# A change to a kernel

A Trainium2 kernel in raw Bass. Each change is traced through the code before it is run; then its result is given, and at the end why.

## The inputs

From the reference program:

~~~python
D_MODEL = 1024
BATCH = 1
SEQ = 512
DEPTH = 2
D_MIX = D_MODEL
MLA_HEADS = 4
MLA_NOPE = 128
MLA_ROPE = 64
MLA_V = 128
MLA_Q_RANK = 256
MLA_KV_RANK = 128
MLA_WIDTH = MLA_HEADS * MLA_V
ROPE_BASE = 10000.0
Q_BLOCK = 128
RWKV_WIDTH = D_MIX - MLA_WIDTH
RWKV_HEAD = 64
RWKV_HEADS = RWKV_WIDTH // RWKV_HEAD
DECAY_LORA = 64
AAA_LORA = 64
GATE_LORA = 128
GN_EPS = 64e-5
D_FF = 2816
CONV_W = 3
EPS = 1e-6
MLA_SIZES = (MLA_Q_RANK, MLA_KV_RANK, MLA_ROPE)
RWKV_SIZES = (RWKV_WIDTH, RWKV_WIDTH, RWKV_WIDTH, DECAY_LORA, DECAY_LORA, AAA_LORA, AAA_LORA, GATE_LORA)
MLA_IN = MLA_Q_RANK + MLA_KV_RANK + MLA_ROPE
RWKV_IN = 3 * RWKV_WIDTH + 2 * DECAY_LORA + 2 * AAA_LORA + GATE_LORA
D_IN = MLA_IN + RWKV_IN
kernel_name = 'hybrid_mla_rwkv7_convffn_adaln_encoder'
~~~

The reference program's inputs, by name, type and shape:

~~~text
x: float32 [1, 512, 1024]
c: float32 [1, 1024]
positions: int32 [1, 512]
ada_w: float32 [2, 1024, 6144]
ada_b: float32 [2, 6144]
w_in: float32 [2, 1024, 2368]
mla_q_norm: float32 [2, 256]
mla_w_uq: float32 [2, 256, 768]
mla_kv_norm: float32 [2, 128]
mla_w_ukv: float32 [2, 128, 1024]
mla_out_norm: float32 [2, 512]
rwkv_mu: float32 [2, 2, 1920]
rwkv_w0: float32 [2, 2, 512]
rwkv_w2: float32 [2, 2, 64, 512]
rwkv_a0: float32 [2, 2, 512]
rwkv_a2: float32 [2, 2, 64, 512]
rwkv_g2: float32 [2, 128, 512]
rwkv_k_k: float32 [2, 512]
rwkv_k_a: float32 [2, 512]
rwkv_r_k: float32 [2, 8, 64]
rwkv_gn_g: float32 [2, 512]
rwkv_gn_b: float32 [2, 512]
w_out: float32 [2, 1024, 1024]
ffn_w_up: float32 [2, 1024, 5632]
ffn_conv_w: float32 [2, 3, 2816]
ffn_conv_b: float32 [2, 2816]
ffn_w_down: float32 [2, 2816, 1024]
final_norm: float32 [1024]
~~~

## The kernel

This version passes the check below. Parts that the changes do not touch are left out, as marked.

~~~python
import numpy as np
import concourse.bass as bass
from concourse import mybir
from contextlib import ExitStack
F32 = mybir.dt.float32
F32R = mybir.dt.float32r
I32 = mybir.dt.int32
ALU = mybir.AluOpType
ACT = mybir.ActivationFunctionType
AX = mybir.AxisListType
P = 128
DM, SEQ, DEPTH = 1024, 512, 2
# ... lines 13 to 17 left out
RB = RW // P
C = 64
NCH = SEQ // C
# ... lines 21 to 26 left out
NPROJ = 19
NTILE = NPROJ + KD
# ... lines 29 to 47 left out
        self.sem, self.names, self.turn = sem, names, 0
        self.index = {n: i for i, n in enumerate(names)}
        assert len(self.index) == len(names)
    def one(self, name):
        assert self.names[self.turn % len(self.names)] == name, (name, self.names[self.turn % len(self.names)])
        self.turn += 1
        return 1
    def at(self, name, rnd):
        return (rnd + 1) * len(self.names) + (self.index[name] + 1)
    def before(self, name, rnd):
        return rnd * len(self.names) + (self.index[name] + 1)
def trunk(nc, x, c, pos, cst, prm, tiles, mlp, ada, mlaw, lora, out):
    ctx = ExitStack()
    with ctx:
# ... lines 62 to 67 left out
        def steps(name, names):
            return Steps(ctx.enter_context(nc.semaphore(name)), names)
# ... lines 70 to 94 left out
        WORK, WORK_R = two_names("work", 24224)
# ... lines 96 to 104 left out
        at = lambda t, b: t[:, bass.ds(b * SEQ, SEQ)]
# ... lines 106 to 163 left out
        XT = [view(WORK, 10240 + 1024 * p, 2, NCH, C) for p in range(2)]
# ... lines 165 to 210 left out
        spl_a = steps("spl_a", [f"t{k}" for k in range(3)])
        spl_q = steps("spl_q", [f"t{k}" for k in range(3)])
        y_a = steps("y_a", [f"y{k}" for k in range(KD)])
        y_v = steps("y_v", [f"y{k}" for k in range(KD)])
        msp_a = steps("msp_a", ["h0", "h1"])
        msp_q = steps("msp_q", ["l0"])
        msp_v = steps("msp_v", ["l1"])
        act_a = steps("act_a", ["h0", "h1"])
        act_v = steps("act_v", ["l0", "l1"])
        lay_v = steps("lay_v", ["modA", "modA1", "w0h", "kah", "kac", "rkh", "mu01", "muc", "modB", "modB1", "modC"])
        in_a = steps("in_a", ["raw0", "raw1", "raw2", "raw3", "xw", "xa", "txw", "xg", "txg"])
        in_v = steps("in_v", ["xw1", "xw2", "xa1", "xa2", "xg1", "xg2", "sxg"])
        rkv_a = steps("rkv_a", ["r", "k", "v"])
        rkv_v = steps("rkv_v", ["r1", "r2", "k1", "k2", "v1", "v2"])
        sta_p = steps("sta_p", ["s0", "s1", "s2", "perm"] + [f"s{i}" for i in range(3, 7)])
        sta_a = steps("sta_a", ["sq0", "sq1", "sq2", "ln0", "ln1", "rs0", "rs1"] + [n for b in range(RB) for n in (f"sq{3 + b}", f"ln{2 + b}")]
                      + [f"rs{2 + b}" for b in range(RB)])
        sta_v = steps("sta_v", ["kp1", "kp2", "kp3", "kpm0", "kpm1", "qn0", "qn1", "kvn"] + [f"kk{b}" for b in range(4)]
                      + [f"kkn{b}" for b in range(4)])
        att_a = ["qA", "qB", "qp"]
        att_v = ["kA", "kB", "v0", "v1", "rp1", "rp2", "rp3"]
        att_p = ["qA", "qB", "qp", "kA", "kB", "v0", "v1", "perm"]
        for i in range(10):
            if i < 8:
                att_p.append(f"sc{i}")
                att_v += [f"mx{i}", f"nm{i}"]
                att_a.append(f"ex{i}")
            if 1 <= i < 9:
                att_v += [f"rc{i - 1}", f"pn{i - 1}"]
            if i >= 2:
                att_p.append(f"tr{i - 2}")
                att_a.append(f"pt{i - 2}")
            if i in (6, 9):
                att_p.append(f"pv{i // 9}")
            if i in (7, 9):
                att_v.append(f"o{i // 9}")
        att_a, att_v, att_p = steps("att_a", att_a), steps("att_v", att_v), steps("att_p", att_p)
        on_a = steps("on_a", [f"sq{i}" for i in range(4)] + ["ln", "rs"])
        on_p = steps("on_p", [f"s{i}" for i in range(4)])
        on_v = steps("on_v", [f"y{i}" for i in range(4)])
        D2, H2 = range(2), range(2)
        ear_p = steps("ear_p", ["W0", "W1", "A0", "A1"])
        ear_a = steps("ear_a", ["W0", "W1", "l0", "l1", "A0", "A1"])
        pre_a = steps("pre_a", ["Pp0", "Pi0", "Pp1", "Pi1", "f0", "f1"])
        vr_a = steps("vr_a", ["vr"])
        pre_v = steps("pre_v", ["cw0", "cw1"] + [f"{n}{d}" for d in D2 for n in ("z", "zf", "r", "em", "bb", "b")]
                      + [f"{n}{d}" for d in D2 for n in ("kd", "k")])
        bon_v, bon_p = steps("bon_v", ["kbs", "kbr", "bon"]), steps("bon_p", ["BON"])
        tri_p, tri_a = steps("tri_p", ["B0", "B1"]), steps("tri_a", [f"B{d}{e}" for d in D2 for e in D2])
        inv_v = steps("inv_v", ["in", "half", "x1"] + [f"{n}{i}" for i in range(2, 8) for n in "mx"]
                      + ["m8", "t8", "r8", "n8", "x8", "xa", "xb", "m16", "t16", "n160", "n161", "x160", "x161", "join", "out", "d0", "d1"])
        inv_a = steps("inv_a", ["low", "x22", "ra", "rb"])
        lev_p = steps("lev_p", ["X0", "X1", "T0", "T1", "Z0", "Z1"])
        lev_a = steps("lev_a", ["X0", "X1", "D0", "D1", "T0", "T1", "Z0", "Z1"])
        sc_p = steps("sc_p", ["G0", "K0", "G1", "L0", "K1"] + [n for s in range(NCH) for n in ([f"R{s}"] if s else []) + [f"SA{s}"]
                     + ([f"G{s + 2}"] if s < NCH - 2 else []) + (["S0", "L1"] if s == 0 else [f"L{s + 1}", f"S{s}"] if s < NCH - 1 else [])
                     + ([f"K{s + 2}"] if s < NCH - 2 else [])] + ["Y"])
        sc_a = steps("sc_a", ["T0", "R0", "SA0", "T1"] + [n for s in range(1, NCH) for n in [f"R{s}"] + ([f"T{s + 1}"] if s < NCH - 1 else []) + [f"SA{s}"]])
        sc_v = steps("sc_v", ["G0", "G1"] + [n for s in range(NCH - 1) for n in [f"S{s}"] + ([f"G{s + 2}"] if s < NCH - 2 else [])])
# ... lines 270 to 275 stand in the diff
        dnw_p = steps("dnw_p", ["w"])
        down_p = steps("down_p", [f"m{m}" for m in range(KD)])
        passed = {"sp": sem("sp_passed"), "pe": sem("pe_passed"), "dve": sem("dve_passed"), "pool": sem("pool_passed")}
        def settle(eng, name):
            eng.sem_inc(passed[name], 1)
        def credit(eng, mine):
            for s in mine:
                eng.sem_inc(s.sem, len(s.names))
        block = ctx.enter_context(nc.Block())
        @block.sync
        def _(sp):
            sp.dma_start(CACT, c.partition_broadcast(P)).then_inc(c_in, 16)
            for j in range(4):
                sp.dma_start(ADA0[j], ada[j]).then_inc(ada0_in[0], 16)
            sp.dma_start(CST[:, :], cst).then_inc(const_in, 16)
            sp.dma_start(X[:, :].rearrange("p (k t) -> p k t", k=KD), x).then_inc(x_in, 16)
            for j in range(4, 16):
                sp.dma_start(ADA0[j], ada[j]).then_inc(ada0_in[j // 4], 16)
            sp.dma_start(PR[:, :], prm[0]).then_inc(prm_in, 16)
            for s in range(3):
                sp.dma_start(ring[s], tiles[s]).then_inc(ring_in[s], 16)
            sp.dma_start(POS_IN.bitcast(I32), pos.partition_broadcast(P)).then_inc(pos_in, 16)
            def load_tile(l, t):
                sp.wait_ge(tile_done.sem, l * NTILE + t + (3 + 1))
                sp.dma_start(ring[t % 3], tiles[l * NTILE + t + 3]).then_inc(ring_in[t % 3], 16)
            def load_ada(n):
                sp.wait_ge(ada_done.sem, n * 2 + 42)
                settle(sp, "sp")
                for u in range(2):
                    sp.dma_start(ADA[u], ada[n * 2 + (40 + u)]).then_inc(ada_in[u], 16)
            def load_rest(n):
                if n >= 2:
                    sp.wait_ge(ada_done.sem, ada_done.at("a1", 8 + n - 2))
                    settle(sp, "sp")
                for u in range(2):
                    sp.dma_start(ADAX[n % 2][u], ada[16 + 2 * n + u]).then_inc(adax_in[n % 2], 16)
            for l in range(DEPTH):
                if l:
                    sp.wait_ge(up_v.sem, up_v.before("a1", l * (NF // 2)))
                    sp.dma_start(PR[:, :], prm[l]).then_inc(prm_in, 16)
                if l == 0:
                    sp.wait_ge(nrm_v.sem, nrm_v.at(f"l{KD - 1}", 0))
                    for n in range(2):
                        load_rest(n)
                else:
                    load_ada(26)
                for t in range(7):
                    load_tile(l, t)
                    if l == 0 and t >= 5:
                        load_rest(t - 3)
                    if l and t == 5:
                        load_ada(27)
                sp.wait_ge(att_p.sem, att_p.before("v1", l * 2))
                sp.dma_start(MW, mlaw[l, 0]).then_inc(mla_in, 16)
                for b in range(RB):
                    for i in range(3):
                        sp.wait_ge(tile_done.sem, l * NTILE + b * 3 + (7 + i + 4))
                        sp.dma_start(ring[(7 + i) % 3], tiles[l * NTILE + b * 3 + (7 + i + 3)]).then_inc(
# ... lines 334 to 340 left out
                for hp in range(HEADS // 2):
                    if hp:
                        sp.wait_ge(att_p.sem, att_p.before("v1", l * 2 + hp))
                        sp.dma_start(MW, mlaw[l, hp]).then_inc(mla_in, 16)
                    if l == 0 and hp == 0:
# ... lines 346 to 353 left out
                for t in range(NPROJ, NPROJ + 2):
# ... lines 355 to 357 left out
                for t in range(NPROJ + 2, NTILE - 3):
# ... lines 359 to 361 left out
                for t in range(NTILE - 3, NTILE):
# ... lines 363 to 396 left out
            for s in range(3):
                sp.wait_ge(ring_in[s], 16 * (DEPTH * NTILE // 3 + 1))
# ... lines 399 to 405 left out
        def _(pe):
            credit(pe, [tile_done, nrm_p, sta_p, att_p, on_p, ear_p, bon_p, tri_p, lev_p, sc_p, tl_p, up_p, dnw_p, down_p])
# ... lines 408 to 476 left out
                        for e in range(2):
                            m = mi(d, e, c)
                            ins = mm(PS[1 + e][64 * e:64 * e + 32, (d * NCH + c) * 32:(d * NCH + c) * 32 + 32], X0T[32:64, m, :],
                                     XD[32:64, m, :], start=True, stop=True)
                            if d == 1 and c == NCH - 1:
                                own(lev_p, ins, f"Z{e}")
                scan_tokens(it, b, 1)
            pairs = [(d, e) for d in D2 for e in range(2)]
            def corner(t, d, e):
                return t[64 * e:64 * e + 64, d * C:(d + 1) * C]
            def scan_gram(it, s):
                p = it % 2
                if s:
                    pe.wait_ge(sc_v.sem, sc_v.at(f"G{s - 1}", it))
                else:
                    pe.wait_ge(sc_v.sem, sc_v.before(f"G{NCH - 1}", it))
                    pe.wait_ge(pre_v.sem, pre_v.at("k1", it))
                for d in D2:
                    for e in range(2):
                        rows = slice(64 * e, 64 * e + 64)
                        last = mm(PS[3 + e][:, d * P:(d + 1) * P], BK[p][d][rows, s, :, :], ZR[p][d][rows, s, :, :], start=True, stop=True)
                own(sc_p, last, f"G{s}")
            def scan_tokens(it, b, s):
                p = it % 2
                if s:
                    pe.wait_ge(sc_a.sem, sc_a.at(f"T{s - 1}", it))
                else:
                    pe.wait_ge(sc_a.sem, sc_a.before(f"T{NCH - 1}", it))
                    pe.wait_ge(vr_a.sem, vr_a.at("vr", it))
                for d in D2:
                    pe.transpose(PS[7][:, d * P:(d + 1) * P], BK[p][d][:, s, :, :].rearrange("p a t -> p (a t)"), ident)
                o = (V0 + b) * SEQ + C * (s - 1)
                pe.transpose(PS[7][:, 2 * P:3 * P], MIX[:, o:o + P], ident)
                own(sc_p, pe.transpose(PS[7][:, 3 * P:4 * P], VBR[p][:, C * s:C * s + P], ident), f"K{s}")
            def scan_values(it, s):
                pe.wait_ge(sc_v.sem, sc_v.at(f"G{s}", it))
                pe.wait_ge(sc_a.sem, sc_a.at(f"T{s}", it))
                for d, e in pairs:
                    last = mm(corner(PS[0], d, e), GR[s % 3][:, e, d, 0:C], TV[s % 2][:, 1, d, e * C:(e + 1) * C],
                              start=(d == 0), stop=(s == 0), skip_group_check=True)
                own(sc_p, last, f"L{s}")
            def natural(s, d):
                c = s if d == 0 else NCH - 1 - s
                return slice(c * C, (c + 1) * C)
            def scan_state(it, s):
                cur = SM[s % 2]
                pe.wait_ge(sc_v.sem, sc_v.at(f"S{s - 1}", it))
                for d, e in pairs:
                    rows = slice(64 * e, 64 * e + 64)
                    last = mm(corner(PS[0], d, e), ZR[it % 2][d][rows, s, 0, :], cur[rows, d, :], start=False, stop=True, skip_group_check=True)
                own(sc_p, last, f"R{s}")
                for d, e in pairs:
                    rows = slice(64 * e, 64 * e + 64)
                    mm(PS[2][rows, natural(s, d)], cur[rows, d, :], ZR[it % 2][d][rows, s, 1, :], start=False, stop=False, skip_group_check=True)
                if s < NCH - 1:
# ... lines 532 to 537 stand in the diff
                for d, e in pairs:
                    rows = slice(64 * e, 64 * e + 64)
                    last = mm(corner(PS[1], d, e), XT[it % 2][rows, d, s, :], RHS[rows, d, :], start=(s in (0, NCH - 1) and d == 0), stop=True,
                              skip_group_check=True)
                own(sc_p, last, f"SA{s}")
            def scan_update(it, s):
                pe.wait_ge(sc_a.sem, sc_a.at(f"SA{s}", it))
                t = TV[s % 2]
                if s < NCH - 1:
                    for d, e in pairs:
                        last = mm(corner(PS[1][:, 2 * P:3 * P], d, e), t[:, 0, d, e * C:(e + 1) * C], t[:, 1, d, e * C:(e + 1) * C],
                                  start=False, stop=True, skip_group_check=True)
                    own(sc_p, last, f"S{s}")
                if s == 0:
                    pe.wait_ge(tl_a.sem, tl_a.before("y", it))
                for d, e in pairs:
                    last = mm(PS[2][64 * e:64 * e + 64, natural(s, d)], t[:, 1, d, e * C:(e + 1) * C], GR[s % 3][:, e, d, C:2 * C],
                              start=(s == 0 and d == 0), stop=(s == NCH - 1), skip_group_check=True)
                return last
            def tail_centre(it):
                pe.wait_ge(tl_a.sem, tl_a.at("y", it))
                pe.wait_ge(tl_v.sem, tl_v.before("gt", it))
                own(tl_p, mm(PS[5][:, :], centre, YS, start=True, stop=True), "cen")
            def tail_variance(it):
                pe.wait_ge(tl_a.sem, tl_a.at("sq", it))
                own(tl_p, mm(PS[6][:, :], head_ones, YQ, start=True, stop=True), "GV")
            def tail_gate(it, b):
                pe.wait_ge(tl_a.sem, tl_a.at("ln", it))
                own(tl_p, mm(PS[6][:, :], l_rw[:, b, 2, :], mix(XG), start=True, stop=True), "gate")
            def rwkv_round(l, cur, nxt):
                it, new, old = l * RB + cur, l * RB + nxt, l * RB + cur - 1
                scan, build, trail, early = cur >= 0, nxt < RB, cur > 0, nxt + 1 < RB
                for s in range(NCH):
                    if scan:
                        if s:
                            scan_state(it, s)
                        if trail and s == 1:
                            if build:
                                pe.wait_ge(tri_a.sem, tri_a.at("B10", new))
                            tail_centre(old)
                        scan_solve(it, s)
                        if s < NCH - 2:
                            scan_gram(it, s + 2)
                        if 0 < s < NCH - 1:
                            scan_values(it, s + 1)
                        last = scan_update(it, s)
                        if s == 0 and build:
                            rwkv_triangle(new, 1)
                        if s == 0:
                            scan_values(it, 1)
                        if s < NCH - 2:
                            scan_tokens(it, cur, s + 2)
                    if trail and s == 2:
                        if build:
                            pe.wait_ge(tri_a.sem, tri_a.at("B11", new))
# ... lines 593 to 627 left out
            def project(l, t, bank, part):
                pe.wait_ge(spl_q.sem, l * NTILE + t + (1 + 3))
# ... lines 630 to 632 left out
            def out_start(l, m, first, last):
                if first == 0:
                    pe.wait_ge(spl_q.sem, l * NTILE + NPROJ + m + (1 + 3))
                pe.wait_ge(y_v.sem, y_v.at(f"y{last - 1}", l))
                products(NPROJ + m, OUT_BANK[m], yhk, ylk, first, last)
            for l in range(DEPTH):
                norm_sums(2 * l)
                pe.wait_ge(spl_q.sem, l * NTILE + 2 + 3)
# ... lines 641 to 653 left out
                for b in range(RB):
                    for i in range(3):
                        t, bank = 7 + i, 4 + i
                        pe.wait_ge(spl_q.sem, l * NTILE + b * 3 + (t + 1 + 3))
# ... lines 658 to 667 left out
                for hp in range(HEADS // 2):
                    it = l * 2 + hp
# ... lines 670 to 693 left out
                    for i in range(10):
# ... lines 695 to 719 left out
                        if hp and i == 0:
# ... lines 721 to 723 left out
                        if hp and i == 3:
                            rwkv_early(l * RB, 0, 1)
                        if hp and i in (7, 8):
# ... lines 727 to 746 left out
                for m in range(2, KD):
                    pe.wait_ge(spl_q.sem, l * NTILE + NPROJ + m + (1 + 3))
                    if m >= 4:
                        pe.wait_ge(x_ready.sem, x_ready.at(f"x{m - 4}", 2 * l + 1))
                    products(NPROJ + m, OUT_BANK[m % 4], yhk, ylk, 0, KD)
# ... lines 752 to 754 left out
                def up_tile(i, q):
                    pe.wait_ge(up_v.sem, up_v.before(f"a{q}", l * (NF // 2) + i))
                    for half, part in enumerate((msp_q, msp_v)):
# ... lines 758 to 763 left out
                pe.wait_ge(msp_q.sem, msp_q.at("l0", l * NMLP))
# ... lines 765 to 775 left out
                def down_tile(w, q, first, final):
                    for j, part in enumerate((msp_q, msp_v)):
# ... lines 778 to 797 left out
        def _(act):
            credit(act, [pro_a, nrm_a, in_a, rkv_a, sta_a, att_a, on_a, ear_a, pre_a, vr_a, tri_a, inv_a, lev_a, sc_a, tl_a, up_a, spl_a, y_a, msp_a, act_a])
# ... lines 800 to 810 left out
            def split_tile(l, t):
                act.wait_ge(ring_in[t % 3], (l * (NTILE // 3) + (t // 3 + 1)) * 16)
# ... lines 813 to 886 left out
            def diagonal(it, q):
                src = XD[32 * q:32 * q + 32].rearrange("p (d e c) t -> p e d c t", d=2, e=2)[:, 1]
                own(lev_a, F(XT[it % 2][64 + 32 * q:96 + 32 * q, :, :, 32 * q:32 * q + 32], src, ACT.Identity), f"D{q}")
            def level(it, early):
# ... lines 891 to 902 left out
                for e in range(2):
                    act.wait_ge(lev_p.sem, lev_p.at(f"Z{e}", it))
                    rows = slice(64 * e, 64 * e + 32)
                    own(lev_a, F(XT[it % 2][rows, :, :, 32:64], PS[1 + e][rows, :].rearrange("p (d c t) -> p d c t", d=2, c=NCH), ACT.Identity), f"Z{e}")
# ... lines 907 to 987 left out
            for l in range(DEPTH):
# ... lines 989 to 997 left out
                for j in range(4):
                    split_tile(l, j + 2)
                    act.wait_ge(tile_done.sem, l * NTILE + (j + 1 + 3))
# ... lines 1001 to 1006 left out
                for j, name in enumerate(("xw", "xa", "xg")):
                    split_tile(l, j + 6)
                    act.wait_ge(tile_done.sem, l * NTILE + (4 + j + 1 + 3))
# ... lines 1010 to 1022 left out
                for b in range(RB):
                    for i, name in enumerate("rkv"):
                        s = (9 + i) % 3
                        act.wait_ge(ring_in[s], (l * (NTILE // 3) + b + ((9 + i) // 3 + 1)) * 16)
# ... lines 1027 to 1031 left out
                        act.wait_ge(tile_done.sem, l * NTILE + b * 3 + (7 + i + 1 + 3))
# ... lines 1033 to 1037 left out
                for hp in range(HEADS // 2):
                    it = l * 2 + hp
# ... lines 1040 to 1043 left out
                    if hp == 0:
# ... lines 1045 to 1047 left out
                    for i in range(10):
# ... lines 1049 to 1060 left out
                        if hp and i == 1:
                            early_decay(l * RB, 0)
                        if hp and i == 2:
                            early_shift(l * RB)
                        if hp and i == 4:
                            early_rate(l * RB, 0)
                        if hp and i in (5, 6):
                            grown(l * RB, i - 5)
                            shrunk(l * RB, i - 5)
                        if hp and i == 7:
                            for d in D2:
                                factor(l * RB, 0, d)
                        if hp and i == 8:
                            triangle(l * RB, 0)
                        if hp and i == 9:
# ... lines 1076 to 1097 left out
                for t in range(NPROJ + 2, NTILE):
                    if t >= NPROJ + 4:
                        square(2 * l + 1, t - NPROJ - 4)
                    split_tile(l, t)
                def first_half():
                    act.wait_ge(tile_done.sem, (l + 1) * NTILE + 3)
# ... lines 1104 to 1139 left out
        def _(dve):
            credit(dve, [x_ready, ada_done, pro_v, nrm_v, lay_v, in_v, rkv_v, sta_v, att_v, on_v, pre_v, bon_v, inv_v, sc_v, tl_v, up_v, y_v, msp_v, act_v])
# ... lines 1142 to 1159 left out
            def ada_rest(n):
                dve.wait_ge(adax_in[n % 2], (n // 2 + 1) * 32)
                ada_cols(16 + 2 * n, 8 + n, ADAX[n % 2])
# ... lines 1163 to 1199 left out
            def lanes_ready():
                dve.memset(XL[:, :], 0.0).then_inc(lane_v, 1)
                dve.wait_ge(lane_v, 1)
                dve.tensor_copy(XL[:, :].rearrange("p (a x) -> p a x", x=33)[:, :, 0], ones[:, 0:32]).then_inc(lane_v, 1)
                for p in range(2):
                    dve.memset(VBR[p][:, 0:C], 0.0).then_inc(lane_v, 1)
# ... lines 1206 to 1310 left out
            def diagonal(it, q):
                dve.wait_ge(inv_v.sem, inv_v.at("out", it))
                src = XD[32 * q:32 * q + 32].rearrange("p (d e c) t -> p e d c t", d=2, e=2)[:, 0]
                own(inv_v, dve.tensor_copy(XT[it % 2][32 * q:32 * q + 32, :, :, 32 * q:32 * q + 32], src), f"d{q}")
# ... lines 1315 to 1319 left out
                dve.wait_ge(sc_p.sem, sc_p.at(f"S{s}", it))
                own(sc_v, TTT(SM[(s + 1) % 2], PS[1][:, 2 * P:3 * P].rearrange("p (d v) -> p d v", d=2),
                              EM[it % 2][:, :, s].unsqueeze(2).to_broadcast([P, 2, C]), ALU.mult), f"S{s}")
            def tail_norm(it, b):
                dve.wait_ge(tl_p.sem, tl_p.at("gate", it))
                dve.wait_ge(tl_a.sem, tl_a.at("rs", it))
                own(tl_v, STT(YQ, mix(R0 + b), col(PR, b + PRM["gn_g"]), YQ, ALU.mult, ALU.mult), "g1")
                dve.wait_ge(tl_v.sem, tl_v.at("g1", it))
                own(tl_v, STT(YQ, YQ, col(PR, b + PRM["gn_b"]), yk(4 + b), ALU.add, ALU.add), "g2")
                dve.wait_ge(tl_v.sem, tl_v.at("g2", it))
                own(tl_v, TTT(yk(4 + b), YQ, PS[6][:, :], ALU.mult), "gt")
            def y_rest(l, k):
                dve.wait_ge(y_a.sem, y_a.at(f"y{k}", l))
                TTT(ylk(k), yk(k), plain(yhk(k)), ALU.subtract).then_inc(y_v.sem, y_v.one(f"y{k}"))
            def attention_rows(l):
                dve.wait_ge(on_a.sem, on_a.at("rs", l))
                for i in range(4):
                    STT(yk(i), yk(i), PR[:, PRM["out_gain"] + i:PRM["out_gain"] + i + 1], rs[1], ALU.mult, ALU.mult).then_inc(
                        on_v.sem, on_v.one(f"y{i}"))
            def rwkv_round(l, cur, nxt):
                it, new, old = l * RB + cur, l * RB + nxt, l * RB + cur - 1
                scan, build, trail, early = cur >= 0, nxt < RB, cur > 0, nxt + 1 < RB
                for s in range(NCH):
                    if scan and s < NCH - 1:
                        scan_state(it, s)
                    if scan and s < NCH - 2:
                        scan_ring(it, s + 2)
                    if build:
                        if s == 0:
                            inverse_in(new)
                            inverse_half(new)
                        if s == 1:
                            if not scan:
                                attention_rows(l)
                            inverse_8(new, 1, 5)
                        if s == 2:
                            inverse_8(new, 5, 8)
                            inverse_16_first(new)
                        if s == 3:
                            inverse_16_second(new)
                            inverse_16_end(new)
                        if s == 4:
                            bonus_end(new, nxt)
                            inverse_32_first(new)
                        if s == 5:
                            inverse_32_mid(new)
                        if s == 6:
                            inverse_32_second(new)
                        if s == 7:
                            if trail:
                                tail_norm(old, cur - 1)
                            if early:
                                for d in D2:
                                    decay_sum(new + 1, d)
# ... lines 1374 to 1379 stand in the diff
                        if s == 6:
                            y_rest(l, 4)
                            y_rest(l, 5)
                            tail_norm(old, cur - 1)
                            y_rest(l, KD - 2)
                if build:
                    scan_ring(new, 0)
                    if early:
                        if scan:
                            dve.wait_ge(sc_p.sem, sc_p.at("Y", it))
                        queries(new + 1, nxt + 1, 0)
                        removals(new + 1, nxt + 1, 0)
                    for q in range(2):
                        diagonal(new, q)
                    if early:
                        queries(new + 1, nxt + 1, 1)
                        removals(new + 1, nxt + 1, 1)
                    scan_ring(new, 1)
                    if early:
                        for d in D2:
                            keys(new + 1, nxt + 1, d)
                        bonus(new + 1, nxt + 1)
            def norm_rows(n, sc, sh):
                def rest(k):
                    dve.wait_ge(nrm_a.sem, nrm_a.at(f"h{k}", n))
                    STT(hlk(k), hk(k), MOD[:, sh + k:sh + k + 1], plain(hhk(k)), ALU.add, ALU.subtract).then_inc(
                        nrm_v.sem, nrm_v.one(f"l{k}"))
                dve.wait_ge(nrm_a.sem, nrm_a.at("rstd", n))
                for k in range(KD):
                    STT(hk(k), xk(k), MOD[:, sc + k:sc + k + 1], rs[1], ALU.mult, ALU.mult).then_inc(nrm_v.sem, nrm_v.one(f"t{k}"))
                    if k:
                        rest(k - 1)
                rest(KD - 1)
            def rest_mlp(l, u, q):
                dve.wait_ge(msp_a.sem, msp_a.at("h1", l * NMLP + u))
                TTT(MW_L[q][:, 1], MW_IN[q][:, 1], plain(MW_H[q][:, 1]), ALU.subtract).then_inc(msp_v.sem, msp_v.one("l1"))
            def shift(bank, dst, j, s, a, b, rnd):
                STT(dst[:, 1:SEQ], PS[bank][:, 0:SEQ - 1], col(PR, j + PRM["mu0"]), dst[:, 1:SEQ], ALU.mult, ALU.add).then_inc(s.sem, s.one(a))
                dve.wait_ge(s.sem, s.at(a, rnd))
                return STT(dst[:, 0:SEQ - 1], PS[bank][:, 1:SEQ], col(PR, j + PRM["mu1"]), dst[:, 0:SEQ - 1], ALU.mult, ALU.add)
            for l in range(DEPTH):
                dve.wait_ge(prm_in, (l + 1) * 16)
                dve.wait_ge(mod_kept, 8 if l == 0 else l * 24 + 22)
                def lay(ins, name):
                    ins.then_inc(lay_v.sem, lay_v.one(name))
                    dve.wait_ge(lay_v.sem, lay_v.at(name, l))
                pcol = lambda n, w: PR[:, PRM[n]:PRM[n] + w]
                dcol = lambda n, w: DR[:, DRV[n]:DRV[n] + w]
                lay(TTT(MOD[:, 0:16], MODR[:, 0:16], PR[:, 0:16], ALU.add), "modA")
                lay(TSC(MOD[:, 8:16], MOD[:, 8:16], 1.0, None, ALU.add), "modA1")
                lay(TSC(dcol("w0h", 16), pcol("w0", 16), 0.5, None, ALU.mult), "w0h")
                lay(TSC(dcol("ka_h", 4), pcol("k_a", 4), 0.5, None, ALU.mult), "kah")
                lay(TSC(dcol("ka_c", 4), pcol("k_a", 4), -0.5, 1.0, ALU.mult, ALU.add), "kac")
                lay(TSC(dcol("r_kh", 4), pcol("r_k", 4), 0.5, None, ALU.mult), "rkh")
# ... lines 1434 to 1439 left out
                for j, name in enumerate(("xw", "xa", "xg")):
                    dve.wait_ge(in_a.sem, in_a.at(name, l))
                    shift(4 + j, mix((XW, XA, XG)[j]), j, in_v, f"{name}1", f"{name}2", l).then_inc(in_v.sem, in_v.one(f"{name}2"))
                    if l == 0:
                        ada_rest(j)
# ... lines 1445 to 1467 left out
                for b in range(RB):
                    for i, name in enumerate("rkv"):
                        dve.wait_ge(rkv_a.sem, rkv_a.at(name, l * RB + b))
                        shift(4 + i, MIX[:, bass.ds(b * SEQ + 4 * i * SEQ, SEQ)], b * 3 + (3 + i), rkv_v, f"{name}1", f"{name}2",
                              l * RB + b).then_inc(rkv_v.sem, rkv_v.one(f"{name}2"))
                        if i == 1:
                            dve.wait_ge(rkv_v.sem, rkv_v.at("k2", l * RB + b))
                            TSC(mix(KK0 + b), mix(K0 + b), PR[:, PRM["k_k"] + b:PRM["k_k"] + b + 1], None, ALU.mult).then_inc(
                                sta_v.sem, sta_v.one(f"kk{b}"))
                    if l == 0:
                        ada_rest(3 + b)
                for hp in range(HEADS // 2):
                    it = l * 2 + hp
                    for j, name in enumerate(("kA", "kB")):
                        dve.wait_ge(att_p.sem, att_p.at(name, it))
                        dve.tensor_copy(KN[:, j, :], PS[3 + j][:, :]).then_inc(att_v.sem, att_v.one(name))
                    for j in range(2):
                        dve.wait_ge(att_p.sem, att_p.at(f"v{j}", it))
                        dve.tensor_copy(VT_A[:, 2 * j:2 * j + 2, :], PS[5 + j][:, :].rearrange("p (a b) -> p a b", a=2)).then_inc(
                            att_v.sem, att_v.one(f"v{j}"))
                    dve.wait_ge(att_p.sem, att_p.at("perm", it))
                    dve.wait_ge(att_a.sem, att_a.at("qp", it))
                    TTT(KT1, QPR, cos, ALU.mult).then_inc(att_v.sem, att_v.one("rp1"))
                    TTT(KT2, PS[7][:, :], sin, ALU.mult).then_inc(att_v.sem, att_v.one("rp2"))
                    dve.wait_ge(att_v.sem, att_v.at("rp2", it))
                    TTT(QPE, KT1, KT2, ALU.add).then_inc(att_v.sem, att_v.one("rp3"))
                    for i in range(10):
                        if i < 8:
                            dve.wait_ge(att_p.sem, att_p.at(f"sc{i}", it))
                            dve.tensor_reduce(nmax[:, i:i + 1], PS[(0, 1, 7)[i % 3]][:, :], AX.X, ALU.max).then_inc(
                                att_v.sem, att_v.one(f"mx{i}"))
                            dve.wait_ge(att_v.sem, att_v.at(f"mx{i}", it))
                            TSC(nmax[:, i:i + 1], nmax[:, i:i + 1], -1.0, None, ALU.mult).then_inc(att_v.sem, att_v.one(f"nm{i}"))
                        if l == 0 and hp == 0 and i == 6:
                            ada_rest(7)
                        if hp == 0 and 2 <= i < 6:
                            dve.wait_ge(sta_a.sem, sta_a.at(f"rs{i}", l))
                            TTT(mix(KK0 + i - 2), mix(KK0 + i - 2), LOGS[i], ALU.mult).then_inc(sta_v.sem, sta_v.one(f"kkn{i - 2}"))
                        if 1 <= i < 9:
                            j = i - 1
                            dve.wait_ge(att_a.sem, att_a.at(f"ex{j}", it))
                            dve.reciprocal(rsum[:, j:i], rsum[:, j:i]).then_inc(att_v.sem, att_v.one(f"rc{j}"))
                            dve.wait_ge(att_v.sem, att_v.at(f"rc{j}", it))
                            TSC(PB[j % 3], PB[j % 3], rsum[:, j:i], None, ALU.mult).then_inc(att_v.sem, att_v.one(f"pn{j}"))
                        if i in (7, 9):
                            e = i // 9
                            dve.wait_ge(att_p.sem, att_p.at(f"pv{e}", it))
                            dve.tensor_copy(Y[:, bass.ds(hp * (2 * SEQ) + e * SEQ, SEQ)], PS[4][:, :]).then_inc(
                                att_v.sem, att_v.one(f"o{e}"))
                        if hp and i == 4:
                            for d in D2:
                                decay_sum(l * RB, d)
                        if hp and i in (6, 7):
                            queries(l * RB, 0, i - 6)
                            removals(l * RB, 0, i - 6)
                        if hp and i == 8:
# ... lines 1524 to 1535 stand in the diff
                lay(TTT(MOD[:, 16:40], MODR[:, 16:40], PR[:, 16:40], ALU.add), "modB")
                lay(TSC(MOD[:, 32:40], MOD[:, 32:40], 1.0, None, ALU.add), "modB1")
                tail_norm(l * RB + RB - 1, RB - 1)
                y_rest(l, KD - 1)
                if l == 0:
                    dve.wait_ge(x_again, 16)
                for m in range(KD):
                    dve.wait_ge(tile_done.sem, l * NTILE + (NPROJ + m + 1 + 3))
                    STT(xk(m), PS[OUT_BANK[m % 4]][:, :], MOD[:, 16 + m:17 + m], xk(m), ALU.mult, ALU.add).then_inc(x_ready.sem, x_ready.one(f"x{m}"))
                rest_mlp(l, 0, 0)
                norm_rows(2 * l + 1, 32, 24)
                def up_tiles(first, count, ada_from):
                    with dve.Fori(0, count) as i:
                        it = l * (NF // 2) + i + first
                        for q in range(2):
                            rest_mlp(l, i * 2 + (2 * first + q + 1), 1 - q)
                            dve.wait_ge(up_a.sem, up_a.at(f"cv{q}", it))
                            STT(CV[q][:, 1:SEQ], PS[2 * q][:, 0:SEQ - 1], col(PR, i * 2 + (PRM["conv_w"] + 2 * first + q)),
                                CV[q][:, 1:SEQ], ALU.mult, ALU.add).then_inc(up_v.sem, up_v.one(f"c1{q}"))
                            dve.wait_ge(up_v.sem, up_v.at(f"c1{q}", it))
                            STT(CV[q][:, 0:SEQ - 1], PS[2 * q][:, 1:SEQ], col(PR, i * 2 + (PRM["conv_w"] + 2 * NF + 2 * first + q)),
                                CV[q][:, 0:SEQ - 1], ALU.mult, ALU.add).then_inc(up_v.sem, up_v.one(f"c2{q}"))
                            if ada_from is not None:
                                ada_cols(i * 4 + (ada_from + 2 * q), i * 2 + (20 + 2 * first + q))
                            dve.wait_ge(up_a.sem, up_a.at(f"th{q}", it))
                            STT(TH[q], TH[q], 1.0, CV[q], ALU.add, ALU.mult).then_inc(up_v.sem, up_v.one(f"s{q}"))
                            dve.wait_ge(up_v.sem, up_v.at(f"s{q}", it))
                            dve.wait_ge(up_p.sem, up_p.at(f"v{q}", it))
                            STT(MIX[:, bass.ds(i * (2 * SEQ) + (2 * first + q) * SEQ, SEQ)], PS[2 * q + 1][:, :], 0.5, TH[q], ALU.mult,
                                ALU.mult).then_inc(up_v.sem, up_v.one(f"a{q}"))
                if l + 1 < DEPTH:
                    up_tiles(0, 2, 40)
                    dve.wait_ge(mod_kept, 24)
                else:
                    dve.wait_ge(mod_kept, 48)
                lay(TTT(MOD[:, 40:48], MODR[:, 40:48], PR[:, 40:48], ALU.add), "modC")
                if l + 1 < DEPTH:
                    up_tiles(2, NF // 2 - 2, 0)
                else:
                    up_tiles(0, NF // 2, None)
                def rest_acts(w, q):
                    for j in range(2):
                        block, rest = (t[:, bass.ds(w * (2 * SEQ) + j * SEQ, SEQ)] for t in (MIX, MIX_R))
                        dve.wait_ge(act_a.sem, act_a.at(f"h{j}", l * NDN + w))
                        TTT(rest, block, plain(ACT_H[q][:, j, :]), ALU.subtract).then_inc(act_v.sem, act_v.one(f"l{j}"))
                rest_acts(0, 0)
                rest_acts(1, 1)
                rest_mlp(l, NUP + 1, 1)
                with dve.Fori(1, NDN // 2) as i:
                    for q in range(2):
                        rest_acts(i * 2 + q, q)
                        rest_mlp(l, i * 2 + (NUP + q), q)
                        if l + 1 < DEPTH and q == 0:
                            ada_cols(i * 2 + 34, i + 41)
                rest_acts(NDN - 1, 0)
                rest_mlp(l, NMLP - 1, 0)
                for m in range(KD):
                    dve.wait_ge(down_p.sem, down_p.at(f"m{m}", l))
                    STT(xk(m), PS[DN_BANK[m]][:, :], MOD[:, 40 + m:41 + m], xk(m), ALU.mult, ALU.add).then_inc(
                        x_ready.sem, x_ready.one(f"x{m}"))
            dve.wait_ge(nrm_a.sem, nrm_a.at("rstd", 2 * DEPTH))
            for k in range(KD):
                STT(xk(k), xk(k), CST[:, K_GAIN + k:K_GAIN + k + 1], rs[1], ALU.mult, ALU.mult).then_inc(
# ... lines 1599 to 1605 stand in the diff
                pool.tensor_tensor(ring_l[s], ring[s], plain(ring_h[s]), ALU.subtract).then_inc(spl_q.sem, spl_q.one(f"t{s}"))
            def rest_mlp(n, q):
                pool.wait_ge(msp_a.sem, msp_a.at("h0", n))
                pool.tensor_tensor(MW_L[q][:, 0], MW_IN[q][:, 0], plain(MW_H[q][:, 0]), ALU.subtract).then_inc(
                    msp_q.sem, msp_q.one("l0"))
            for l in range(DEPTH):
                with pool.Fori(0, (NPROJ + 2) // 3) as i:
                    for t in range(3):
# ... lines 1614 to 1619 stand in the diff
                with pool.Fori(0, NMLP // 2) as i:
                    for q in range(2):
                        rest_mlp(l * NMLP + i * 2 + (1 + q), 1 - q)
def _blocks(w, starts, width=P):
    rows = w.shape[0]
    return np.stack([w[:, s:s + width].reshape(rows // P, P, width).transpose(1, 0, 2) for s in starts])
def _columns(v):
    return np.ascontiguousarray(v.reshape(-1, P).T)
def _constants():
    cst = np.zeros((P, NCST), np.float32)
    i = np.arange(P)
    cst[:, K_ID:K_ID + P] = np.eye(P)
    cst[:, K_ONE:K_ONE + P] = 1
    cst[:, K_BD:K_BD + P] = i[:, None] // 64 == i[None, :] // 64
    cst[i, K_SWAP + (i ^ 32)] = 1
    cst[:, K_CEN:K_CEN + P] = np.eye(P) - (i[:, None] // C == i[None] // C) / C
    for d in range(2):
        t = i[None] % C if d == 0 else C - 1 - i[None] % C
        cst[:, K_GM + P * d:K_GM + P * d + P] = np.where(i[None] < C, (i[:, None] >= C) & (i[:, None] % C < i[None]), i[:, None] % C <= t)
    cst[:, K_SCAN:K_SCAN + SEQ] = np.arange(SEQ) % C != 0
    half = ROPE // 2
    cst[:, K_FREQ] = (np.float32(10000.0) ** (-np.arange(half, dtype=np.float32) / np.float32(half)))[i % half]
    for e in range(2):
        cst[:, K_HEAD + e] = i // 64 == e
    cst[:, K_SIGN] = np.where(i % 64 < 32, -1, 1)
    cst[:, K_EPS], cst[:, K_GNEPS], cst[:, K_KKEPS] = EPS, GN_EPS, KK_EPS
    return cst
def kernel(**inputs):
    import concourse.bacc as bacc
    from concourse.bass_utils import run_bass_kernel_spmd
    a = {k: np.asarray(v) for k, v in inputs.items()}
    cst = _constants()
    cst[:, K_GAIN:K_GAIN + KD] = _columns(a["final_norm"])
    arrays = {"x_dram": np.ascontiguousarray(a["x"][0].T.reshape(KD, P, SEQ).transpose(1, 0, 2)),
              "c_dram": a["c"].reshape(1, DM), "pos_dram": a["positions"].reshape(1, SEQ),
              "cst_dram": cst}
    prm, tiles, mlp, ada, mlaw, lora = [], [], [], [], [], []
    base = 448
    for l in range(DEPTH):
        win = a["w_in"][l]
        kpe = np.concatenate([win[:, :384], win[:, 384:448], win[:, 384:448], win[:, base + 1536:]], axis=1)
        rkv = win[:, base:base + 1536]
        tiles.append(np.concatenate([_blocks(kpe, range(0, 896, P)),
                                     _blocks(rkv, [i * 512 + b * P for b in range(RB) for i in range(3)]),
                                     _blocks(a["w_out"][l], range(0, DM, P))]))
        wu = a["ffn_w_up"][l]
        g, v = _blocks(wu[:, :FF], range(0, FF, P)), _blocks(wu[:, FF:], range(0, FF, P))
        wd = a["ffn_w_down"][l].reshape(NDN, 2, P, KD, P).transpose(0, 2, 1, 3, 4)
        mlp.append(np.concatenate([np.stack([g, v], axis=2), wd]))
        ada.append(a["ada_w"][l].T.reshape(48, P, DM))
        uq = a["mla_w_uq"][l].reshape(2, P, HEADS, NOPE + ROPE)
        ukv = a["mla_w_ukv"][l].reshape(P, HEADS, NOPE + VD)
        pairs = []
        for hp in range(2):
            h0, h1 = 2 * hp, 2 * hp + 1
# ... lines 1675 to 1702 left out
~~~

## The check

Each version is built for the chip and then run in the instruction-level simulator with its race detector on. The run must end, and the outputs must be finite and agree with the reference within bounds. A version can fail by a data race, a semaphore race, a deadlock, NaN or inf, wrong values, a read of memory that it has not written, or a refusal by the build. The simulator fills memory that was never written with NaN and refuses most reads of bytes that still belong to an earlier tile.

## Change 1, to the kernel above

~~~diff
--- before.py
+++ after.py
@@ -270,6 +270,7 @@
         tl_p, tl_a = steps("tl_p", ["cen", "GV", "gate"]), steps("tl_a", ["y", "sq", "cp", "ln", "rs"])
         tl_v = steps("tl_v", ["g1", "g2", "gt"])
         lane_v = sem("lane_v")
+        zero_q = steps("zero_q", [f"z{p}{e}" for p in range(2) for e in range(2)])
         up_p = steps("up_p", ["g0", "v0", "g1", "v1"])
         up_a = steps("up_a", ["cv0", "th0", "cv1", "th1"])
         up_v = steps("up_v", [f"{n}{q}" for q in range(2) for n in ("c1", "c2", "s", "a")])
@@ -532,6 +533,8 @@
                     mm(PS[1][:, 2 * P:3 * P], ident, cur.rearrange("p d v -> p (d v)"), start=True, stop=False, skip_group_check=True)
             def scan_solve(it, s):
                 pe.wait_ge(sc_a.sem, sc_a.at(f"R{s}", it))
+                if s == 0 and it % RB < 2:
+                    pe.wait_ge(zero_q.sem, zero_q.at(f"z{it % RB}1", it // RB))
                 if s == 0:
                     pe.wait_ge(inv_v.sem, inv_v.at("d1", it))
                     pe.wait_ge(lev_a.sem, lev_a.at("Z1", it))
@@ -1374,6 +1377,8 @@
                             inverse_32_end(new)
                             inverse_out(new)
                     if trail and not build:
+                        if l == 0 and s in (2, 5):
+                            ada_rest(10 if s == 2 else 11)
                         if s in (1, 3):
                             y_rest(l, s - 1)
                             y_rest(l, s)
@@ -1524,12 +1529,9 @@
                             for d in D2:
                                 keys(l * RB, 0, d)
                             bonus(l * RB, 0)
-                    if l == 0:
-                        ada_rest(8 + 2 * hp)
-                        ada_rest(9 + 2 * hp)
-                for p in range(2):
-                    for e in range(2):
-                        dve.memset(XT[p][64 * e + 32:64 * e + 64, :, :, 0:32], 0.0).then_inc(lane_v, 1)
+                    if l == 0 and hp == 0:
+                        ada_rest(8)
+                        ada_rest(9)
                 for cur in range(-1, RB):
                     rwkv_round(l, cur, cur + 1)
                 dve.wait_ge(mod_kept, 20 if l == 0 else l * 24 + 24)
@@ -1599,7 +1601,7 @@
                     x_ready.sem, x_ready.one(f"x{k}"))
         @block.gpsimd
         def _(pool):
-            credit(pool, [spl_q, msp_q])
+            credit(pool, [spl_q, msp_q, zero_q])
             def rest_tile(t, n):
                 s = t % 3
                 pool.wait_ge(spl_a.sem, n + (1 + 3))
@@ -1614,6 +1616,9 @@
                         rest_tile(t, l * NTILE + i * 3 + t)
                 pool.wait_ge(att_p.sem, att_p.at("pv1", l * 2 + 1))
                 settle(pool, "pool")
+                for p in range(2):
+                    for e in range(2):
+                        pool.memset(XT[p][64 * e + 32:64 * e + 64, :, :, 0:32], 0.0).then_inc(zero_q.sem, zero_q.one(f"z{p}{e}"))
                 for t in range(NPROJ + 2, NTILE):
                     rest_tile(t, l * NTILE + t)
                 rest_mlp(l * NMLP, 0)
~~~

### Trace

1. The hunks in order.
- Hunk 1: new semaphore `zero_q`, names z00, z01, z10, z11.
- Hunk 2: TensorE `scan_solve` waits on `zero_q` at s == 0 when `it % RB < 2`.
- Hunk 3: VectorE runs `ada_rest(10)` at s = 2 and `ada_rest(11)` at s = 5 of the last `rwkv_round`, layer 0. Touches `adax_in`, `ADAX`, `ada_done`.
- Hunk 4: `ada_rest(10)` and `(11)` leave the attention loop; the four VectorE memsets of `XT` and their `lane_v` increments go.
- Hunk 5: GpSimd credits `zero_q`.
- Hunk 6: GpSimd issues the four memsets of `XT[p][64e+32:64e+64, :, :, 0:32]` after the wait on `pv1`.

2. Counts of `zero_q`. Four names; `credit` adds 4. `at(name, rnd) = (rnd+1)*4 + index + 1`. RB = 4 (RWKV width 512 over P = 128).
- it = 0: z01, round 0, value 6. it = 1: z11, value 8.
- it = 2, 3: no wait; TensorE passed 6 and 8 earlier in its stream.
- it = 4: 10. it = 5: 12. it = 6, 7: none.
GpSimd raises the count 4 → 8 in layer 0 and 8 → 12 in layer 1. Every value is reached. `one()` sees z00, z01, z10, z11 in list order, outside `Fori`, so the assert holds.

3. Can a wait be met by different increments? All increments come from GpSimd: the sequencer credit at the start, then four engine instructions per layer. Each memset spans 32 partitions, two Q7 cores; the Trainium skill, "GPSIMD Engine Reference", gives FIFO per core and completion once all eight cores signal, so z01 does not complete ahead of z00. Layer 1's increments come after `att_p.at("pv1", 3)`, long after TensorE passed 6 and 8. The count 6 therefore means z00 and z01, which are both zero blocks of `XT[0]`; `p = it % 2` matches `it % RB` for it % RB < 2.

4. Operand legality. `XT` is a view of `WORK` in SBUF; GpSimd memset on SBUF is allowed. Starts are partitions 32 and 96, 32 partitions each, free pattern 2 × 8 × 32 with row step 64. Nothing touches PSUM.

5. Write after earlier use of those bytes. `XT` lies at `WORK` 10240 to 12287 and is zeroed every layer, which suggests aliasing with attention buffers. The memsets follow `pool.wait_ge(att_p.sem, att_p.at("pv1", l * 2 + 1))` and `settle(pool, "pool")`. `pv1` at hp = 1 is the last name of `att_p`, so TensorE's attention matmuls are finished. VectorE's `pn7` and ScalarE's `pt7` feed `tr7` and `pv1`. After `pv1` VectorE does `o1`, reading `PS[4]` and writing `Y`. The old memsets also followed `o1`, `keys` and `bonus` of the last trips in VectorE's stream; the new ones are not ordered with those. Whether any of them uses `WORK` 10240 to 12287 is decided in lines 106 to 210, left out. In layer 1, the reads of `XT` by layer 0's `scan_solve` precede `pv1` of it = 3 on TensorE, where matmuls complete in program order.

6. Other writers of `XT`, with rows 64e + r and columns t.
- VectorE `diagonal` q = 0: partitions 0:32, columns 0:32; q = 1: 32:64, columns 32:64.
- ScalarE `diagonal`: 64:96, columns 0:32; 96:128, columns 32:64.
- ScalarE `Z{e}`: 64e:64e+32, columns 32:64.
- Memsets: 32:64 and 96:128, columns 0:32.
The four blocks per half are disjoint and cover all 64 × 64, so those writers need no order with the memsets. The printed reader is `mm(corner(PS[1], d, e), XT[it % 2][rows, d, s, :], ...)`, behind the new wait at s = 0; later s follow on the same queue.

7. Cycle through `zero_q`? GpSimd reaches the memsets after `Fori(0, 7)` over 21 tiles and the `pv1` wait. That point was reached in the same way before. The memsets add no wait. TensorE waits on them in round cur = 0, after it has itself issued `pv1`. Tile 20's `rest_tile` needs SyncE to load it; that load is issued from `load`-type lines at t = 17, ahead of the attention part of SyncE's stream. ScalarE's split of tiles 19, 20 is in lines left out; its place is unchanged. The printed ScalarE splits of tiles from NPROJ + 2 come later and GpSimd takes those after the memsets.

8. Removed `lane_v` increments. The old block added 4 per layer. Did a wait depend on them? The one printed wait is `dve.wait_ge(lane_v, 1)` in `lanes_ready`, met by the `XL` memset. Other waits would stand in left-out lines. The removed block carried no waits of its own.

9. Moved `ada_rest`. Order on VectorE in layer 0: 0 to 2, 3 to 6, 7, then 8, 9 after hp = 0, then 10, 11. The sequence of `ada_done` increments is unchanged. Round cur = 3, nxt = 4: `trail` true, `build` false, so the branch is taken in this round alone, and the added calls run once each, in layer 0.
- n = 10: `adax_in[0] >= 6 * 32 = 192`, loads 0, 2, …, 10 at 32 each.
- n = 11: `adax_in[1] >= 192`.
`load_rest(10)` waits for `a1` of round 16, from `ada_rest(8)`; `load_rest(11)` for round 17, from `ada_rest(9)`. Both stand after hp = 0 as before, so the loads are issued as before, and the old code already had them land before the RWKV rounds.

10. Who waits on the later finish? `ada_rest(11)` ends round 19. `dve.wait_ge(mod_kept, 20 ...)` follows the `rwkv_round` loop, so both calls still precede it; the increments of `mod_kept` are in left-out lines. If another engine raises it after waiting on `ada_done`, that wait sits where the old code put it, and a position before its RWKV work would now hang. SyncE's `load_ada(0)` waits `n * 2 + 42 = 42`; with two names, `at("a1", 19) = 20 * 2 + 2 = 42`. So the count 42 is now reached only at s = 5 of the last round. Does VectorE need a later SyncE load before then? The `y_rest` calls at s = 1, 3 wait on `y_a`, from ScalarE. Where `load_ada(0)` stands against the tile loads is in lines 346 to 396, left out. The printed lines show no cycle.

11. Lifetime of `ADAX`. The buffers are now read until the last round. Is that space reused by RWKV data? The views are left out. The old reads after hp = 1 already coexisted with the early RWKV buffers of parity 0, but not with the scan buffers or parity 1. No printed line names `ADAX` as a destination except in `load_rest`, and none does after n = 11.

12. Neighbours of the added calls. At s = 2 and 5 of the last round VectorE runs `scan_state` and `scan_ring` on `SM`, `PS[1]`, `GR`; `ada_cols` reads `ADAX` and its body is left out. On GpSimd the next instruction is `rest_tile`, on `ring_l`, behind its own `spl_a` wait and on other bytes.

13. Weighing. No printed line yields a certain fault. The possible ones, all resting on left-out lines, rank as follows: a race of the GpSimd memsets or late `ADAX` reads with aliased `WORK` buffers; a hang from `lane_v` or `load_ada(0)`. The riskiest new access is the GpSimd memset of `XT`, closed before by `pool.wait_ge(att_p.sem, att_p.at("pv1", l * 2 + 1))` and after by `pe.wait_ge(zero_q.sem, ...)` at 6, 8, 10, 12. The version is expected to pass.

Verdict before the run: it passes the check (chance of passing: 66 in 100).

### Result

The version failed with a data race.

~~~text
RaceCondition: Serialization hazard (Pool instruction with Q7 core 2 writing SBUF partitions 32-47 then Pool instruction with Q7 core 0 writing SBUF partitions 32-47): the earlier instruction is Pool instruction #32 and engine Pool is only synchronized with Pool instructions through #30 when the current instruction issues; two Q7 cores both reading, or both writing, the same 16 SBUF partitions at the same time can corrupt data and hang the Pool engine (seen on trn2 hardware). Make the Pool engine wait for the earlier instruction's completion before it issues the current one.
Earlier instruction:
I-12390 :  PL TensorTensor wait:S[spl_a]>=R[Pool_tmp_12387] out=[dt.float32r@proj_weights_parts_set+2048:[[3072, 128], [1, 1024]]] in=[dt.float32@proj_weights_set+2048:[[3072, 128], [1, 1024]], dt.float32@proj_weights_hi_parts_set+2048:[[3072, 128], [1, 1024]]] op=AluOpType.subtract  update:S[spl_q]++1
Current instruction:
I-12395 :  PL Memset out=[dt.float32@work_set+785408:[[24224, 32], [64, 16], [1, 32]]] mode=Const constant=0  update:S[zero_q]++1
~~~

## Trying a fix

The message pairs a Pool TensorTensor that updates spl_q (Pool instruction #32), whose Q7 core 2 writes partitions 32-47, with the Memset on work_set whose core 0 writes the same partitions. The first is a `rest_tile` subtraction on 128 partitions. The second is new: cores are counted from its start partition 32. Pool waits for `pv1`, which proves nothing about the last subtraction, tile NPROJ + 1 = 20. Moving the memsets to GpSimd set this off. A repair can make Pool wait on spl_q for 21 tiles plus the credit of 3, `l * NTILE + NPROJ + 2 + 3`: 24, then 51. After the memsets `rest_tile` spans 128 partitions again; the patch waits there too, on zero_q at z11, 8 then 12. The four memsets map each partition to one core, so none is needed between them.

~~~diff
--- before.py
+++ after.py
@@ -1617,7 +1617,9 @@
                 pool.wait_ge(att_p.sem, att_p.at("pv1", l * 2 + 1))
                 settle(pool, "pool")
+                pool.wait_ge(spl_q.sem, l * NTILE + (NPROJ + 2 + 3))
                 for p in range(2):
                     for e in range(2):
                         pool.memset(XT[p][64 * e + 32:64 * e + 64, :, :, 0:32], 0.0).then_inc(zero_q.sem, zero_q.one(f"z{p}{e}"))
+                pool.wait_ge(zero_q.sem, zero_q.at("z11", l))
                 for t in range(NPROJ + 2, NTILE):
                     rest_tile(t, l * NTILE + t)
~~~

Pool now completes every 128-partition subtraction before the memsets, and the memsets before the next subtraction. Both waits count only increments that Pool has already issued, so they add no cycle, and 24, 51, 8 and 12 are reached exactly. The remaining risk is a fault hidden behind the first: work bytes shared with VectorE or ScalarE data of the attention part, or the later ada_rest calls. These rest on left-out lines, but passing is more likely than not. Chance of passing: 72 in 100.

The patched version passed the check.

The run bears out both waits together: no race is left, and the counts are reached. It was not run on a chip, and neither wait was tested alone. The patch cures the fault and keeps the memsets on GpSimd and the moved `ada_rest` calls. It gives up the overlap between Q7 cores at the border before the memset group. No wait among the four memsets was needed.

## Why change 1 failed

The rule comes from the message: two Q7 cores must not both read, or both write, the same 16 SBUF partitions at once, whatever the bytes. Before the change the memsets ran on VectorE, and the `rest_tile` instructions around them share one core mapping. `settle` is a sequencer increment and does not signal that the last `rest_tile` subtraction is complete.

On trn2 such a meeting has been seen to corrupt data and hang the engine; whether the cores meet depends on timing, and this version was not run on a chip.

The trace in hindsight. Step 12 went wrong: "On GpSimd the next instruction is `rest_tile`, on `ring_l`, behind its own `spl_a` wait and on other bytes." It assumed that disjoint bytes suffice on GpSimd, and it never visited the neighbour before the memsets, the last `rest_tile` of the `Fori`. Step 4 noted "Starts are partitions 32 and 96" and tested only legality. Step 3 cited the Trainium skill, "GPSIMD Engine Reference", for completion order and passed over its warning that consecutive Pool instructions are no barrier between cores. Step 13 called the memset "closed before by" the `pv1` wait, though step 5 had weighed that wait only against work on TensorE, VectorE and ScalarE; its ranked list of possible faults left out a clash among GpSimd's own instructions. Its sentence "No printed line yields a certain fault" was false, and so was its forecast of a pass.

The printed code showed the gap: in the failing version no printed GpSimd line waits on `spl_q`, and the instructions change from 128 partitions to 32 at an offset.

The counts 6, 8, 10, 12, 192 and 42 hold. The suspected aliasing and hangs concern lines that the patched version keeps; the simulator reported neither.

To carry over. When two GpSimd compute instructions give some of the same SBUF partitions to different Q7 cores, as they can when their start partitions differ, and both read or both write those partitions, check that GpSimd knows the earlier one to be complete before it issues the later one, even where the bytes are disjoint. A change that puts such an instruction between others has to be checked on both sides.
